# A change to a kernel

A Trainium2 kernel in Tile. Each change is traced through the code before it is run; then its result is given, and at the end why.

## The inputs

From the reference program:

~~~python
D_MODEL = 1024
BATCH = 1
SEQ = 1024
DEPTH = 1
CHUNK = 64
PLE_DIM = 256
N_MIXERS = 3
LN_EPS = 1e-5
DEEPNORM_ALPHA = (2 * DEPTH) ** 0.25
DEEPNORM_BETA = (8 * DEPTH) ** -0.25
A_HEADS = 4
A_DK = D_MODEL // 8
A_DV = D_MODEL // 4
A_CONV = 4
B_HEADS = 4
B_DK = D_MODEL // 8
B_DV = D_MODEL // 4
B_RANK = 16
B_TAU = 16.0
C_EXPAND = 128
C_HEADS = D_MODEL // C_EXPAND
C_DV = D_MODEL // C_HEADS
N_EXPERTS = 16
N_GROUPS = 4
EXPERTS_PER_GROUP = N_EXPERTS // N_GROUPS
TOP_K = 2
D_EXPERT = D_MODEL // 2
N_A = (DEPTH + N_MIXERS - 1) // N_MIXERS
N_B = (DEPTH + N_MIXERS - 2) // N_MIXERS
N_C = DEPTH // N_MIXERS
A_PROJ = 2 * A_HEADS * A_DK + 2 * A_HEADS * A_DV + 2 * A_HEADS
B_PROJ = 2 * B_HEADS * B_DK + 2 * B_HEADS * B_DV + B_RANK
C_PROJ = 2 * C_HEADS * C_EXPAND + 2 * C_HEADS * C_DV
kernel_name = 'hybrid_mlstm_gla_hgrn2_moe_trunk'
~~~

The reference program's inputs, by name, type and shape:

~~~text
x: float32 [1, 1024, 1024]
p: float32 [1, 1, 1024, 256]
ln1_g: float32 [1, 1024]
ln1_b: float32 [1, 1024]
ln2_g: float32 [1, 1024]
ln2_b: float32 [1, 1024]
mlstm_w_in: float32 [1, 1024, 3080]
mlstm_conv: float32 [1, 4, 1024]
mlstm_gate_b: float32 [1, 8]
mlstm_norm_g: float32 [1, 1024]
mlstm_w_out: float32 [1, 1024, 1024]
gla_w_in: float32 [0, 1024, 3088]
gla_w_a2: float32 [0, 16, 512]
gla_b_a: float32 [0, 512]
gla_norm_g: float32 [0, 1024]
gla_w_out: float32 [0, 1024, 1024]
hgrn_w_in: float32 [0, 1024, 4096]
hgrn_lb: float32 [1, 1024]
hgrn_norm_g: float32 [0, 1024]
hgrn_w_out: float32 [0, 1024, 1024]
router_w: float32 [1024, 16]
router_b: float32 [16]
exp_w_gate: float32 [1, 16, 1024, 512]
exp_w_up: float32 [1, 16, 1024, 512]
exp_w_down: float32 [1, 16, 512, 1024]
ple_w_proj: float32 [1, 256, 1024]
ple_w_gate: float32 [1, 1024, 1024]
~~~

## The kernel

This version passes the check below. Parts that the changes do not touch are left out, as marked.

~~~python
import math
from contextlib import ExitStack
import numpy as np
import concourse.bacc as bacc
import concourse.bass as bass
import concourse.tile as tile
from concourse import mybir
from concourse.bass_utils import run_bass_kernel_spmd
F32 = mybir.dt.float32
F32R = mybir.dt.float32r
BF = mybir.dt.bfloat16
I32 = mybir.dt.int32
AF = mybir.ActivationFunctionType
ALU = mybir.AluOpType
AX = mybir.AxisListType
PSUM = bass.MemoryType.PSUM
DRAM = bass.MemoryType.DRAM
T = 1024
D = 1024
NT = T // 128
ND = D // 128
H = 4
DK = 128
DV = 256
NE = 16
DE = 512
NF = DE // 128
PLE = 256
EPS = 1e-5
ALPHA = 2.0 ** 0.25
KSCALE = DK ** -0.5
BIG = 1.0e38
# ... lines 33 to 38 stand in the diff
    def pool(name, bufs=1, **kw):
        return tc.tile_pool(name=name, bufs=bufs, **kw)
    def f32(ap):
        return ap.bitcast(F32)
    def split(hi, lo, src, eng=None):
        S.activation(hi, src, AF.Copy)
        (eng or V).tensor_tensor(lo, src, f32(hi), op=ALU.subtract)
    def product(ps, terms, start=True, stop=True):
        n = len(terms)
        for i, (a, b) in enumerate(terms):
            PE.matmul(ps, a, b, start=start and i == 0, stop=stop and i == n - 1)
    const = ctx.enter_context(pool("const"))
    dram = ctx.enter_context(tc.tile_pool(name="dram", bufs=1, space=DRAM))
# ... lines 52 to 54 left out
    x1_d = dram.tile([T, D], F32, name="x1_d")
    y_d = dram.tile([OVER + 128 * NOVER, D], F32, name="y_d")
    pp_d = dram.tile([T, D], F32, name="pp_d")
# ... lines 58 to 68 stand in the diff
    slot = rt.tile([128, 2, NT], I32, name="slot")
    wtk = rt.tile([128, 2, NT], F32, name="wtk")
    val = rt.tile([128, NE, NT], F32, name="val")
    slf = rt.tile([128, 2, NT], F32, name="slf")
    rid = rt.tile([128, NE], I32, name="rid")
    trips = rt.tile([128, 1], I32, name="trips")
    obase = rt.tile([128, NE], F32, name="obase")
    oend = rt.tile([128, NE], F32, name="oend")
    c16 = rt.tile([128, 2, NE], F32, name="c16")
    io16, io16r = c16[:, 0], c16[:, 1]
    slots1 = rt.tile([128, 192], BF, name="slots1")
    tokid = rt.tile([128, NT, 2], BF, name="tokid")
    pcol = rt.tile([128, 1], F32, name="pcol")
# ... lines 82 to 90 stand in the diff
        S.dma_start(tk0, io["tokid"])
        S.dma_start(rb, io["rb"].to_broadcast([128, NE]))
        V.tensor_copy(slots1, s192)
        V.tensor_copy(tokid, tk0)
        V.tensor_tensor(trb[:, 0], tri, ident, op=ALU.subtract)
        V.memset(trb[:, 1], 1.0)
    pw = ExitStack()
    with ExitStack() as pa:
        xpool = pa.enter_context(pool("xT"))
        wpool = pa.enter_context(pool("wA"))
        pmm = pa.enter_context(pool("pmm", bufs=3, space=PSUM))
        pr = ExitStack()
        rp = pr.enter_context(pool("rec", bufs=2, side="right"))
# ... lines 104 to 109 stand in the diff
            raw = wpool.tile([128, 1056], F32, name="xr", tag="wr", bufs=3)[:, :512]
            SP.dma_start(raw, io["xt"][half, k])
            split(XH[half][:, k], XL[half][:, k], raw)
        def load_w(src, n):
            raw = wpool.tile([128, 1056], F32, name="wr", tag="wr", bufs=3)[:, :n]
            SP.dma_start(raw, src)
            hi = wpool.tile([128, 1056], F32R, name="wh", tag="wh", bufs=4)[:, :n]
            lo = wpool.tile([128, 1056], F32R, name="wl", tag="wl", bufs=4)[:, :n]
            split(hi, lo, raw)
            return hi, lo
        QK = {}
        def qk_unit(u, first=False):
            wh, wl = load_w(io["wqk"][u], ND * 128)
# ... lines 123 to 127 left out
                ps = pmm.tile([128, 512], F32, name="mm")
# ... lines 129 to 158 left out
                ps = pmm.tile([128, 512], F32, name="mm")
# ... lines 160 to 171 left out
                ps = pmm.tile([128, 512], F32, name="mm")
# ... lines 173 to 195 left out
            pt = psm.tile([128, 128], F32, name="sm")
# ... lines 197 to 199 left out
            br = [pmm.tile([128, 512], F32, name="mm") for _ in range(2)]
# ... lines 201 to 212 left out
            wi = rp.tile([128, NT, 128], F32, name="wi", tag="wt", bufs=2)[:H]
# ... lines 214 to 216 left out
            pb = psm.tile([128, 128], F32, name="sm")
# ... lines 218 to 221 left out
            pa_ = psm.tile([128, 128], F32, name="sm")
# ... lines 223 to 225 left out
            pm = psm.tile([128, 128], F32, name="sm")
# ... lines 227 to 254 left out
                st = psm.tile([128, 128], F32, name="sm")
# ... lines 256 to 277 left out
                kn = psm.tile([128, 128], F32, name="sm")
# ... lines 279 to 310 left out
        for i in range(NOVER):
            SP.dma_start(y_d[OVER + 128 * i:OVER + 128 * i + 128], zt)
# ... lines 313 to 320 left out
                o_unit(h - 2)
        pr.close()
        wo = pw.enter_context(pool("wout", side="right", reuse_waits="tile"))
# ... lines 324 to 330 stand in the diff
        rd = wo.tile([128, H, NT], F32, name="rd")
        V.scalar_tensor_tensor(rd, den, -1.0, den, op0=ALU.mult, op1=ALU.max)
        V.tensor_tensor(rd, rd, flo, op=ALU.max)
        V.reciprocal(rd, rd)
        V.tensor_tensor(tmp, rd, rd, op=ALU.mult)
        V.tensor_tensor(tmp, tmp, ssq, op=ALU.mult)
        S.activation(tmp, tmp, AF.Sqrt, bias=epsc, scale=1.0 / DV)
        V.reciprocal(tmp, tmp)
        V.tensor_tensor(hs, rd, tmp, op=ALU.mult)
        WH, WL = [], []
        def load_wout(k):
            raw = wpool.tile([128, 1056], F32, name="wr", tag="wr", bufs=3)[:, :D]
            SP.dma_start(raw, io["wout"][:, k])
# ... lines 344 to 354 left out
        def transposed(p, hi, lo, tagbase):
# ... lines 356 to 359 left out
                    pt = ptr.tile([128, 4, 128], F32R, name="tr")
# ... lines 361 to 368 left out
            return res
        def mixed(t):
            nm = yp.tile([128, H, DV], F32, name="nm")
            sg = yp.tile([128, H, DV], F32, name="sgm")
            SP.dma_start(nm, num_d[t])
            SP.dma_start(sg, sig_d[t])
# ... lines 375 to 378 left out
            yl = yp.tile([128, D], F32R, name="yl")
            split(yh, yl, nm.rearrange("p h e -> p (h e)"), G)
            return transposed(yp, yh, yl, "yt")
# ... lines 382 to 388 stand in the diff
        b1 = op.tile([128, D], F32, name="b1", bufs=1)
        rr = op.tile([128, ND, NE], F32, name="rr", bufs=1)
        RW = op.tile([128, ND, 2, NE], F32R, name="RW", bufs=1)
        RZ = op.tile([128, ND, 2, NE], F32R, name="RZ", bufs=1)
        st2 = op.tile([32, NE], F32, name="st2", bufs=1)
        S.dma_start(g1, io["ln1_g"].to_broadcast([128, D]))
        S.dma_start(b1, io["ln1_b"].to_broadcast([128, D]))
        S.dma_start(rr, io["rw"])
        S.dma_start(st2, io["st2"])
        split(RW[:, :, 0], RW[:, :, 1], rr)
        V.tensor_copy(RZ[:, :, 0], f32(RW[:, :, 0]))
        V.tensor_scalar(RZ[:, :, 1], rr, 0.0, None, op0=ALU.mult)
        def project(t, yt, ps, n):
# ... lines 402 to 429 left out
            pl = prt.tile([128, 512], F32, name="pl")
# ... lines 431 to 442 left out
                ps = pmm.tile([128, 512], F32, name="mm")
# ... lines 444 to 456 left out
        for k in range(2):
            raw = op.tile([128, D], F32, name="wor", tag="xres", bufs=2)
            SP.dma_start(raw, io["ppw"][:, k])
            split(PH[:, k], PL[:, k], raw)
        for t in range(NT):
            praw = op.tile([128, 2, 128], F32, name="praw")
            SP.dma_start(praw, io["pt"][t])
            pth = op.tile([128, 2, 128], F32R, name="pth")
            ptl = op.tile([128, 2, 128], F32R, name="ptl")
            split(pth, ptl, praw)
            po = op.tile([128, D], F32, name="po")
            for n in range(2):
                ps = pmm.tile([128, 512], F32, name="mm")
                ns = slice(512 * n, 512 * n + 512)
                for k in range(2):
                    product(ps, [(pth[:, k], PH[:, k, ns]), (pth[:, k], PL[:, k, ns]),
# ... lines 473 to 626 stand in the diff
            for c in range(NT):
                PE.matmul(pi[:width, :2], e[:, c], tokid[:, c], start=c == 0, stop=c == NT - 1)
            idx = mp.tile([128, 1], I32, name="idx", bufs=4)
            idf = mp.tile([128, 2], F32, name="idf", bufs=4)
            V.tensor_copy(idf[:width], pi[:width, :2])
            V.tensor_tensor(idx[:width], idf[:width, 0:1], idf[:width, 1:2], op=ALU.add)
            return idx
        def gather_x(idx, n):
            xg = mp.tile([128, D], F32, name="xg", tag="xg")
            G.indirect_dma_start(out=xg[:n], out_offset=None, in_=x1_d,
                                 in_offset=bass.IndirectOffsetOnAxis(ap=idx[:n, :1], axis=0))
            xh = mp.tile([128, D], F32R, name="xh", bufs=1)
            xl = mp.tile([128, D], F32R, name="xl", bufs=1)
            split(xh[:n], xl[:n], xg[:n])
            return xh, xl
# ... lines 642 to 646 left out
                    pt = ptr.tile([128, 4, 128], F32R, name="tr")
# ... lines 648 to 656 left out
        def tr_mini(hi, lo, nk, name):
            dst = mp.tile([128, nk, 128], F32R, name=name, bufs=1)
            for q in range(nk // 4):
                pt = ptr.tile([128, 4, 128], F32R, name="tr")
                for k in range(4):
                    kk = 4 * q + k
                    for i, src in enumerate((hi, lo)):
                        PE.transpose(pt[:, k, 64 * i:64 * i + 64], src[:64, 128 * kk:128 * kk + 128],
                                     identr[:64, :64])
                (S.activation(dst[:, 4 * q:4 * q + 4], f32(pt), AF.Copy) if q % 2 == 0 else
                 V.tensor_copy(dst[:, 4 * q:4 * q + 4], f32(pt)))
            return dst
        def first_full(x, w):
            ps = pmm.tile([128, 512], F32, name="mm")
            xh, xl = x
            for k in range(ND):
                wh, wl = w[k // 4]
                product(ps, [(xh[:, k], wh[:, k % 4]), (xh[:, k], wl[:, k % 4]),
                             (xl[:, k], wh[:, k % 4])], k == 0, k == ND - 1)
            return ps
        def first_mini(x, w):
            ps = pmm.tile([128, 512], F32, name="mm")
            for k in range(ND):
                wh, wl = w[k // 4]
                product(ps, [(x[:, k], wh[:, k % 4]), (x[:, k], wl[:, k % 4])], k == 0, k == ND - 1)
            return ps
        def fold(ps, dst):
            t = mp.tile([64, 512], F32, name="fold", bufs=1)
            S.activation(t, ps[64:], AF.Copy)
            V.tensor_tensor(dst, ps[:64], t, op=ALU.add)
        def hidden(g, u, n):
            sg = mp.tile([128, DE], F32, name="sg", bufs=1)
            S.activation(sg[:n], g[:n], AF.Silu)
            V.tensor_tensor(sg[:n], sg[:n], u[:n], op=ALU.mult)
            hh = mp.tile([128, DE], F32R, name="hh", bufs=1)
            hl = mp.tile([128, DE], F32R, name="hl", bufs=1)
            split(hh[:n], hl[:n], sg[:n])
            return hh, hl
        def full_out(h, w, dst):
            hh, hl = h
            yo = mp.tile([128, D], F32, name="yo")
            for n in range(2):
                ps = pmm.tile([128, 512], F32, name="mm")
                ns = slice(512 * n, 512 * n + 512)
                for k in range(NF):
                    wh, wl = w[k // 2]
                    product(ps, [(hh[:, k], wh[:, k % 2, ns]), (hh[:, k], wl[:, k % 2, ns]),
                                 (hl[:, k], wh[:, k % 2, ns])], k == 0, k == NF - 1)
                S.activation(yo[:, ns], ps, AF.Copy)
            dst(yo)
        def mini_out(h, w, dst):
            yo = mp.tile([128, D], F32, name="yo")
            for n in range(2):
                ps = pmm.tile([128, 512], F32, name="mm")
                ns = slice(512 * n, 512 * n + 512)
                for k in range(NF):
                    wh, wl = w[k // 2]
                    product(ps, [(h[:, k], wh[:, k % 2, ns]), (h[:, k], wl[:, k % 2, ns])],
                            k == 0, k == NF - 1)
# ... lines 716 to 762 stand in the diff
            ev = SP.value_load(rid[0:1, r:r + 1], min_val=0, max_val=NE - 1)
            def fetch(raw, m, half):
                SP.dma_start(raw, W3[m][bass.ds(ev, 1), half].rearrange("o p f -> (o p) f"))
            FETCH[r] = fetch
        def mark(r):
            width = 192 if mini(r) else 128
            e = mp.tile([128, NT, 192], BF, name="e")
            for c in range(NT):
                V.tensor_scalar(e[:, c, :width], slots1[:, :width], val[:, r, c:c + 1], None, op0=ALU.is_equal)
            EM[r] = e
        def locate(r):
            e = EM[r]
            i0 = find_tokens(e[:, :, :128], 128)
            X[r] = gather_x(i0, 128)
            if mini(r):
                IDX[r] = find_tokens(e[:, :, 128:192], 64)
        def turn(r):
            X[r] = tr_full(*X[r], ND, "xt")
            if mini(r):
                XM[r] = gather_x(IDX[r], 64)
        def turn_mini(r):
            if mini(r):
                XM[r] = tr_mini(*XM[r], ND, "xm")
        def ffirst(r, m, w):
            return first_full(X[r], w)
        def mfirst(r, m, w, name):
            if not mini(r):
                return None
# ... lines 791 to 807 stand in the diff
        for r in range(NE):
            if r < last:
                fetcher(r + 1)
                turn(r + 1)
# ... lines 812 to 822 stand in the diff
                g = first_full(X[r + 1], WG[r + 1])
            hf = tr_full(*hf, NF, "ht")
            if mini(r):
                hm = tr_mini(*hidden(gm, um, 64), NF, "hm")
            if r < last:
# ... lines 828 to 868 stand in the diff
            mv = op.tile([128, 4], F32, name="mv")
            V.bn_aggr(mv[:, 0:2], bs)
            S.activation(mv[:, 2:3], mv[:, 1:2], AF.Sqrt, bias=epsc)
            V.reciprocal(mv[:, 2:3], mv[:, 2:3])
            V.scalar_tensor_tensor(mv[:, 3:4], mv[:, 0:1], -1.0, mv[:, 2:3], op0=ALU.mult, op1=ALU.mult)
# ... lines 874 to 882 stand in the diff
                for q in range(2):
                    pt = ptr.tile([128, 4, 128], F32R, name="tr")
                    for k in range(4):
                        kk = 4 * q + k
                        PE.transpose(pt[:, k], src[:, 128 * kk:128 * kk + 128], identr)
                    if i == 0:
                        S.activation(dst[:, 4 * q:4 * q + 4], f32(pt), AF.Copy)
# ... lines 890 to 907 stand in the diff
    c = lambda a: np.ascontiguousarray(np.asarray(a), dtype=np.float32)
    x2 = c(x)[0]
    w = c(mlstm_w_in)[0]
    kp = lambda a: a.reshape(ND, 128, a.shape[1]).transpose(1, 0, 2)
    nqk = H * DK
    d = {}
    d["x"] = x2
    d["xt"] = x2.reshape(2, 512, ND, 128).transpose(0, 2, 3, 1)
    wq = [w[:, i * 128 + j * nqk:][:, :128] for i in range(H) for j in range(2)]
    d["wqk"] = np.stack([kp(a).reshape(128, ND * 128) for a in wq])
# ... lines 918 to 932 left out
    d["cm"] = np.stack([np.eye(128), low, np.where(low, 0.0, 1.0e5)], axis=1)
    d["sel"] = np.eye(H)[:, :, None] * np.ones(128)
    iota = np.arange(NE)
    d["c16"] = np.stack([iota, NE - iota])[None]
    d["pcol"] = i[:, None]
    d["s192"] = np.arange(1, 193)[None]
    d["tokid"] = np.stack([np.ones((128, 1)) * 128 * np.arange(NT), i[:, None] * np.ones(NT)], axis=2)
    d["rb"] = c(router_b)[None]
    up = lambda a: a.reshape(NE, 2, ND // 2, 128, DE).transpose(0, 1, 3, 2, 4).reshape(NE, 2, 128, -1)
    d["eg"], d["eu"] = up(c(exp_w_gate)[0]), up(c(exp_w_up)[0])
# ... lines 943 to 949 stand in the diff
    io = {n: nc.dram_tensor(n, s, F32, kind="ExternalInput").ap() for n, s in shapes.items()}
    out = nc.dram_tensor("out", (T, D), F32, kind="ExternalOutput").ap()
    with tile.TileContext(nc, schedule_with_timeline_sim=True) as tc, ExitStack() as ctx:
        trunk(ctx, tc, io, out)
def kernel(**inputs):
    arrays = _layout(**inputs)
    nc = bacc.Bacc("TRN2", target_bir_lowering=False, num_devices=1)
    _build(nc, {n: a.shape for n, a in arrays.items()})
    r = run_bass_kernel_spmd(nc, [arrays], core_ids=[0])
    return r.results[0]["out"].reshape(1, T, D)
~~~

## The check

Each version is built for the chip and then run in the instruction-level simulator with its race detector on. The run must end, and the outputs must be finite and agree with the reference within bounds. A version can fail by a data race, a semaphore race, a deadlock, NaN or inf, wrong values, a read of memory that it has not written, or a refusal by the build. The simulator fills memory that was never written with NaN and refuses most reads of bytes that still belong to an earlier tile. Tile gives a tile its slot at its first write; tiles of one tag take their slots in the order in which the code first writes them, while other ready work may be reordered; a deadlock over slots is found when the kernel is built. The race detector takes semaphore waits and drains, with what follows from them, as order. Queue order serves between TensorE's matmuls and transposes, except in the row-tile case below; on another engine it does not order a compute instruction's write after an earlier compute instruction's read, whatever the distance. It also counts as data races, when nothing orders them, two engines on one PSUM bank and 32-partition quadrant, reads included; two matmuls from different row tiles of one tiling mode into one bank and quadrant; and two Pool instructions in which different Q7 cores both read or both write the same 16 partitions, the cores being counted from each operand's start partition. A wait on an engine's compute instruction covers its earlier compute instructions. Most reads of SBUF or PSUM bytes last written under another tensor's name are refused, padding included.

## Change 1, to the kernel above

~~~diff
--- before.py
+++ after.py
@@ -33,6 +33,7 @@
 NMINI = 9
 OVER = 128 * NE + 64 * NMINI
 NOVER = 16
+POOL_SHARE = 4
 def trunk(ctx, tc, io, out):
     nc = tc.nc
     V, S, G, PE, SP = nc.vector, nc.scalar, nc.gpsimd, nc.tensor, nc.sync
@@ -58,11 +59,8 @@
     cm = const.tile([128, 3, 128], F32, name="cm")
     ident, tri, mpos = cm[:, 0], cm[:, 1], cm[:, 2]
     identr = const.tile([128, 128], F32R, name="identr")
-    sel = const.tile([H, H, 128], F32, name="sel")
     onec = const.tile([128, 4], F32, name="onec")
     epsc = const.tile([128, 1], F32, name="epsc")
-    taps = const.tile([128, 2 * H, 4], F32, name="taps")
-    gbias = const.tile([128, 2 * H], F32, name="gbias")
     SPC = const.tile([128, H, NT, 4], F32, name="spc")
     den, ssq, hs, flo = (SPC[:, :, :, i] for i in range(4))
     rt = const
@@ -82,9 +80,12 @@
     trb = rt.tile([128, 2, 128], BF, name="trb")
     rb = rt.tile([128, NE], F32, name="rb")
     LG = rt.tile([128, NT, NE], F32, name="LG")
+    cur = rt.tile([128, 2], F32, name="cur")
+    AB = rt.tile([128, NT, NE], BF, name="AB")
+    ACC = rt.tile([128, NT + 1, NE], BF, name="ACC")
     def routing_constants(p):
-        s192 = p.tile([128, 192], F32, name="s192", bufs=1)
-        tk0 = p.tile([128, NT, 2], F32, name="tk0", bufs=1)
+        s192 = p.tile([128, 1056], F32, name="s192", tag="wr", bufs=3)[:, :192]
+        tk0 = p.tile([128, 1056], F32, name="tk0", tag="wr", bufs=3)[:, :2 * NT].rearrange("p (c i) -> p c i", c=NT)
         S.dma_start(c16, io["c16"].to_broadcast([128, 2, NE]))
         S.dma_start(pcol, io["pcol"])
         S.dma_start(s192, io["s192"].to_broadcast([128, 192]))
@@ -104,6 +105,9 @@
         psm = pr.enter_context(pool("psm", bufs=2, space=PSUM, side="right"))
         pnu = pr.enter_context(pool("pnu", bufs=2, space=PSUM, side="right"))
         puu = pr.enter_context(pool("puu", bufs=1, space=PSUM, side="right"))
+        sel = rp.tile([H, H, 128], F32, name="sel", bufs=1)
+        taps = rp.tile([128, 2 * H, 4], F32, name="taps", bufs=1)
+        gbias = rp.tile([128, 2 * H], F32, name="gbias", bufs=1)
         XH = [xpool.tile([128, ND, 512], F32R, name=f"xh{i}") for i in range(2)]
         XL = [xpool.tile([128, ND, 512], F32R, name=f"xl{i}") for i in range(2)]
         def load_x(half, k):
@@ -324,7 +328,7 @@
         yp = pw.enter_context(pool("yp", side="right", reuse_waits="tile"))
         ptr = pw.enter_context(pool("ptr2", bufs=4, space=PSUM, side="right", reuse_waits="tile"))
         prt = pw.enter_context(pool("prt2", bufs=1, space=PSUM, side="right", reuse_waits="tile"))
-        routing_constants(wo)
+        routing_constants(wpool)
         ng = wo.tile([128, ND], F32, name="ng")
         S.dma_start(ng, io["ng"])
         tmp = wo.tile([128, H, NT], F32, name="tmp")
@@ -382,7 +386,6 @@
         o_unit(3)
         yt = mixed(0)
     with ExitStack() as pb_:
-        rw = pb_.enter_context(pool("route", reuse_waits="tile"))
         op = pb_.enter_context(pool("outp", bufs=2, reuse_waits="tile"))
         pmm = pb_.enter_context(pool("pmm2", bufs=3, space=PSUM, reuse_waits="tile"))
         g1 = op.tile([128, D], F32, name="g1", bufs=1)
@@ -473,154 +476,29 @@
                                  (ptl[:, k], PH[:, k, ns])], k == 0, k == 1)
                 S.activation(po[:, ns], ps, AF.Copy)
             SP.dma_start(pp_d[128 * t:128 * t + 128], po)
-        n = [0]
-        def r3(dt=F32):
-            n[0] += 1
-            return rw.tile([128, NT, NE], dt, name=f"r{n[0]}")
-        def r2(w=NT):
-            n[0] += 1
-            return rw.tile([128, w], F32, name=f"s{n[0]}")
-        def over(a, k=NE):
-            return a[:, :, None].to_broadcast([128, NT, k])
-        def per_e(a):
-            return a[:, None, :].to_broadcast([128, NT, NE])
-        tt = V.tensor_tensor
-        mx, sm = r2(), r2()
-        sc, sel_ = r3(), r3()
-        V.tensor_reduce(mx, LG, axis=AX.X, op=ALU.max)
-        tt(sc, LG, over(mx), op=ALU.subtract)
-        S.activation(sc, sc, AF.Exp)
-        V.tensor_reduce(sm, sc, axis=AX.X, op=ALU.add)
-        V.reciprocal(sm, sm)
-        tt(sc, sc, over(sm), op=ALU.mult)
-        tt(sel_, sc, per_e(rb), op=ALU.add)
-        s4 = sel_.rearrange("p c (g i) -> p (c g) i", i=4)
-        gmx, gmn = (rw.tile([128, NT * 4, 2], F32, name=nn) for nn in ("gmx", "gmn"))
-        tt(gmx, s4[:, :, 0:4:2], s4[:, :, 1:4:2], op=ALU.max)
-        tt(gmn, s4[:, :, 0:4:2], s4[:, :, 1:4:2], op=ALU.min)
-        t1, t2 = (rw.tile([128, NT, 4], F32, name=nn) for nn in ("t1", "t2"))
-        flat = lambda a: a.rearrange("p c g -> p (c g)")
-        tt(flat(t1), gmx[:, :, 0], gmx[:, :, 1], op=ALU.min)
-        tt(flat(t2), gmn[:, :, 0], gmn[:, :, 1], op=ALU.max)
-        tt(t1, t1, t2, op=ALU.max)
-        tt(flat(t2), gmx[:, :, 0], gmx[:, :, 1], op=ALU.max)
-        tt(t1, t2, t1, op=ALU.add)
-        bm = r2()
-        def first_max(a, k):
-            n[0] += 1
-            o = rw.tile([128, NT, k], F32, name=f"oh{n[0]}")
-            V.tensor_reduce(bm, a, axis=AX.X, op=ALU.max)
-            tt(o, a, over(bm, k), op=ALU.is_equal)
-            tt(o, o, io16r[:, None, :k].to_broadcast([128, NT, k]), op=ALU.mult)
-            V.tensor_reduce(bm, o, axis=AX.X, op=ALU.max)
-            tt(o, o, over(bm, k), op=ALU.is_equal)
-            return o
-        og = first_max(t1, 4)
-        og16 = og[:, :, :, None].to_broadcast([128, NT, 4, 4])
-        four = lambda a: a.rearrange("p c (g i) -> p c g i", i=4)
-        msk = r3()
-        V.tensor_copy(four(msk), og16)
-        tt(sel_, sel_, msk, op=ALU.mult)
-        V.tensor_scalar(msk, msk, 1.0, BIG, op0=ALU.subtract, op1=ALU.mult)
-        tt(sel_, sel_, msk, op=ALU.add)
-        oh1 = first_max(sel_, NE)
-        V.scalar_tensor_tensor(flat(sel_), flat(oh1), -3.0 * BIG, flat(sel_), op0=ALU.mult, op1=ALU.add)
-        oh2 = first_max(sel_, NE)
-        ab = r3(BF)
-        tt(ab, oh1, oh2, op=ALU.add)
-        pref = prt.tile([128, 512], F32, name="pl")[:, :NT * NE].rearrange("p (c e) -> p c e", c=NT)
-        cntp = ptr.tile([128, 512], F32, name="tr")[:, :NE]
-        acc = rw.tile([128, NT + 1, NE], BF, name="acc")
-        V.memset(acc[:, 0], 0.0)
-        for c in range(NT):
-            tt(acc[:, c + 1], acc[:, c], ab[:, c], op=ALU.add)
-        PE.matmul(flat(pref), trb[:, 0], flat(ab), start=True, stop=False)
-        PE.matmul(flat(pref), trb[:, 1], flat(acc[:, :NT]), start=False, stop=True)
-        PE.matmul(cntp, trb[:, 1], acc[:, NT], start=True, stop=True)
-        scr = r3()
-        for k, oh in enumerate((oh1, oh2)):
-            tt(scr, sc, oh, op=ALU.mult)
-            V.tensor_reduce(wtk[:, k], scr, axis=AX.X, op=ALU.add)
-        den_ = r2()
-        tt(den_, wtk[:, 0], wtk[:, 1], op=ALU.add)
-        V.reciprocal(den_, den_)
-        tt(wtk, wtk, den_[:, None, :].to_broadcast([128, 2, NT]), op=ALU.mult)
-        cnt, key, rank, cap, base, ob = (r2(NE) for _ in range(6))
-        V.tensor_copy(cnt, cntp)
-        V.scalar_tensor_tensor(key, cnt, 16.0, io16r, op0=ALU.mult, op1=ALU.add)
-        big = rw.tile([128, NE, NE], F32, name="big")
-        rows = lambda a: a[:, :, None].to_broadcast([128, NE, NE])
-        cols = lambda a: a[:, None, :].to_broadcast([128, NE, NE])
-        tt(big, cols(key), rows(key), op=ALU.is_gt)
-        V.tensor_reduce(rank, big, axis=AX.X, op=ALU.add)
-        tt(big, cols(rank), rows(io16), op=ALU.is_equal)
-        tt(big, big, cols(io16), op=ALU.mult)
-        idr = r2(NE)
-        V.tensor_reduce(idr, big, axis=AX.X, op=ALU.add)
-        V.tensor_copy(rid, idr)
-        V.tensor_scalar(cap, rank, float(NMINI), 64.0, op0=ALU.is_lt, op1=ALU.mult)
-        V.tensor_scalar(cap, cap, 128.0, None, op0=ALU.add)
-        V.tensor_scalar(base, rank, float(NMINI), 64.0, op0=ALU.min, op1=ALU.mult)
-        V.scalar_tensor_tensor(base, rank, 128.0, base, op0=ALU.mult, op1=ALU.add)
-        exc = r2(NE)
-        tt(exc, cnt, cap, op=ALU.subtract)
-        ob8 = rw.tile([128, NE, 8], F32, name="ob8")
-        thr = rw.tile([128, 8], F32, name="thr")
-        V.tensor_scalar(thr, io16[:, :8], 128.0, None, op0=ALU.mult)
-        tt(ob8, exc[:, :, None].to_broadcast([128, NE, 8]), thr[:, None, :].to_broadcast([128, NE, 8]),
-           op=ALU.is_gt)
-        V.tensor_reduce(ob, ob8, axis=AX.X, op=ALU.add)
-        zero16 = r2(NE)
-        V.memset(zero16, 0.0)
-        V.tensor_tensor_scan(oend, ob, zero16, 0.0, op0=ALU.add, op1=ALU.add)
-        tt(obase, oend, ob, op=ALU.subtract)
-        V.tensor_copy(trips, oend[:, NE - 1:NE])
-        osl, dlt = r2(NE), r2(NE)
-        V.scalar_tensor_tensor(osl, obase, 128.0, cap, op0=ALU.mult, op1=ALU.subtract)
-        V.tensor_scalar(osl, osl, float(OVER), None, op0=ALU.add)
-        tt(dlt, base, osl, op=ALU.subtract)
-        fit, smat = r3(), r3()
-        tt(fit, pref, per_e(cap), op=ALU.is_lt)
-        tt(smat, pref, per_e(osl), op=ALU.add)
-        tt(scr, fit, per_e(dlt), op=ALU.mult)
-        tt(smat, smat, scr, op=ALU.add)
-        v1 = r3()
-        V.scalar_tensor_tensor(flat(v1), flat(pref), 1.0, flat(fit), op0=ALU.add, op1=ALU.mult)
-        vk = rw.tile([128, NE, NT], F32, name="vk")
-        va = rw.tile([128, 2, NT], F32, name="va")
-        rk = r2()
-        for k, oh in enumerate((oh1, oh2)):
-            tt(scr, smat, oh, op=ALU.mult)
-            V.tensor_reduce(slf[:, k], scr, axis=AX.X, op=ALU.add)
-            tt(scr, v1, oh, op=ALU.mult)
-            V.tensor_reduce(va[:, k], scr, axis=AX.X, op=ALU.add)
-            tt(scr, oh, per_e(rank), op=ALU.mult)
-            V.tensor_reduce(rk, scr, axis=AX.X, op=ALU.add)
-            o = vk if k == 0 else big[:, :, :NT]
-            tt(o, rk[:, None, :].to_broadcast([128, NE, NT]), io16[:, :, None].to_broadcast([128, NE, NT]),
-               op=ALU.is_equal)
-            tt(o, o, va[:, k, None, :].to_broadcast([128, NE, NT]), op=ALU.mult)
-        tt(val, vk, big[:, :, :NT], op=ALU.add)
-        V.tensor_copy(slot, slf)
     pw.close()
     with ExitStack() as pe_:
-        wp = pe_.enter_context(pool("moew", bufs=6))
-        mp = pe_.enter_context(pool("moe", bufs=2))
-        pmm = pe_.enter_context(pool("pmm3", bufs=4, space=PSUM))
-        ptr = pe_.enter_context(pool("ptr3", bufs=3, space=PSUM))
-        pix = pe_.enter_context(pool("pix3", bufs=1, space=PSUM))
-        def split_piece(raw, shape):
-            hi = wp.tile([128, 2048], F32R, name="whi")
-            lo = wp.tile([128, 2048], F32R, name="wlo")
-            split(hi, lo, raw)
+        wp = pe_.enter_context(pool("moew", bufs=6, reuse_waits="tile"))
+        pm_ = ExitStack()
+        mp = pm_.enter_context(pool("moe", bufs=2, side="right", reuse_waits="tile"))
+        pmm = pe_.enter_context(pool("pmm3", bufs=4, space=PSUM, reuse_waits="tile"))
+        ptr = pe_.enter_context(pool("ptr3", bufs=3, space=PSUM, reuse_waits="tile"))
+        pix = pe_.enter_context(pool("pix3", bufs=1, space=PSUM, reuse_waits="tile"))
+        pieces = [0]
+        def new_piece():
+            return (wp.tile([128, 2048], F32R, name="whi"), wp.tile([128, 2048], F32R, name="wlo"))
+        def split_piece(raw, shape, into=None):
+            hi, lo = into or new_piece()
+            pieces[0] += 1
+            split(hi, lo, raw, G if pieces[0] % POOL_SHARE == 0 else V)
             a, b = shape
             return (hi.rearrange("p (a b) -> p a b", a=a), lo.rearrange("p (a b) -> p a b", a=a))
-        def load_part(fetch, m):
+        def load_part(fetch, m, into=(None, None)):
             res = []
             for half in range(2):
                 raw = wp.tile([128, 2048], F32, name="wraw", bufs=4)
                 fetch(raw, m, half)
-                res.append(split_piece(raw, (4, 512) if m < 2 else (2, D)))
+                res.append(split_piece(raw, (4, 512) if m < 2 else (2, D), into[half]))
             return res
         def find_tokens(e, width):
             pi = pix.tile([128, 512], F32, name="pi")
@@ -716,47 +594,6 @@
                 fold(ps, yo[:64, ns])
             dst(yo)
         W3 = (io["eg"], io["eu"], io["ed"])
-        cur = rt.tile([128, 2], F32, name="cur")
-        V.memset(cur, 0.0)
-        V.memset(cur[:, 0:1], float(OVER - 1))
-        n_over = nc.values_load(trips[0:1, 0:1], min_val=0, max_val=NOVER)
-        with tc.For_i(0, n_over):
-            ohb = mp.tile([128, 2, NE], F32, name="ohb", bufs=1)
-            V.tensor_scalar(ohb[:, 0], obase, cur[:, 1:2], None, op0=ALU.is_le)
-            V.tensor_scalar(ohb[:, 1], oend, cur[:, 1:2], None, op0=ALU.is_gt)
-            V.tensor_tensor(ohb[:, 0], ohb[:, 0], ohb[:, 1], op=ALU.mult)
-            V.tensor_tensor(ohb[:, 0], ohb[:, 0], io16, op=ALU.mult)
-            ef = mp.tile([128, 4], F32, name="ef", bufs=1)
-            V.tensor_reduce(ef[:, 0:1], ohb[:, 0], axis=AX.X, op=ALU.add)
-            wi = mp.tile([128, 4], I32, name="wi", bufs=1)
-            for j in range(2):
-                V.tensor_scalar(ef[:, 1:2], ef[:, 0:1], 2.0, float(j), op0=ALU.mult, op1=ALU.add)
-                V.scalar_tensor_tensor(wi[:, j:j + 1], ef[:, 1:2], 128.0, pcol, op0=ALU.mult, op1=ALU.add)
-            V.scalar_tensor_tensor(wi[:, 2:3], cur[:, 0:1], 1.0, pcol, op0=ALU.add, op1=ALU.add)
-            sv = mp.tile([128, 2, NT], F32, name="sv", bufs=1)
-            V.tensor_scalar(sv, slf, cur[:, 0:1], None, op0=ALU.subtract)
-            V.tensor_scalar(sv, sv, 0.0, 129.0, op0=ALU.max, op1=ALU.min)
-            svb = mp.tile([128, 2, NT], BF, name="svb", bufs=1)
-            V.tensor_copy(svb, sv)
-            e2 = mp.tile([128, 2, NT, 128], BF, name="e2", tag="xg")
-            for k in range(2):
-                V.tensor_tensor(e2[:, k], slots1[:, None, :128].to_broadcast([128, NT, 128]),
-                                svb[:, k, :, None].to_broadcast([128, NT, 128]), op=ALU.is_equal)
-            V.tensor_tensor(e2[:, 0], e2[:, 0], e2[:, 1], op=ALU.add)
-            idx = find_tokens(e2[:, 0], 128)
-            x = tr_full(*gather_x(idx, 128), ND, "xt")
-            def fetch(raw, m, half):
-                src = W3[m].rearrange("e i p f -> (e i p) f")
-                G.indirect_dma_start(out=raw, out_offset=None, in_=src,
-                                     in_offset=bass.IndirectOffsetOnAxis(ap=wi[:, half:half + 1], axis=0))
-            g = first_full(x, load_part(fetch, 0))
-            u = first_full(x, load_part(fetch, 1))
-            h = tr_full(*hidden(g, u, 128), NF, "ht")
-            full_out(h, load_part(fetch, 2), lambda yo: G.indirect_dma_start(
-                out=y_d, out_offset=bass.IndirectOffsetOnAxis(ap=wi[:, 2:3], axis=0),
-                in_=yo, in_offset=None))
-            V.tensor_scalar(cur[:, 0:1], cur[:, 0:1], 128.0, None, op0=ALU.add)
-            V.tensor_scalar(cur[:, 1:2], cur[:, 1:2], 1.0, None, op0=ALU.add)
         FETCH, IDX, X, XM, WG, WU, WD, EM = ({} for _ in range(8))
         mini = lambda r: r < NMINI
         def fetcher(r):
@@ -791,17 +628,198 @@
             s_ = mp.tile([64, DE], F32, name=name, bufs=1)
             fold(first_mini(XM[r], w), s_)
             return s_
+        def embed_part(i):
+            res = []
+            for j in range(2):
+                raw = wp.tile([128, 2048], F32, name="wraw", bufs=4)
+                SP.dma_start(raw, io["pgw"][2 * i + j])
+                res.append(split_piece(raw, (2, D)))
+            return res
         last = NE - 1
-        base = lambda r: 128 * r + 64 * min(r, NMINI)
+        first_slot = lambda r: 128 * r + 64 * min(r, NMINI)
+        space = [mp.tile([128, D], F32, name="yo") for _ in range(2)]
+        used = [0, 0]
+        def carve(*shape):
+            n = math.prod(shape)
+            j = 0 if used[0] + n <= D else 1
+            v = space[j][:, used[j]:used[j] + n]
+            used[j] += n
+            assert used[j] <= D
+            if len(shape) == 2:
+                v = v.rearrange("p (a b) -> p a b", a=shape[0])
+            return v
+        r3 = lambda: carve(NT, NE)
+        r2 = lambda w=NT: carve(w)
+        def over(a, k=NE):
+            return a[:, :, None].to_broadcast([128, NT, k])
+        def per_e(a):
+            return a[:, None, :].to_broadcast([128, NT, NE])
+        tt = V.tensor_tensor
+        mx, sm = r2(), r2()
+        sc, sel_ = r3(), r3()
+        V.tensor_reduce(mx, LG, axis=AX.X, op=ALU.max)
+        tt(sc, LG, over(mx), op=ALU.subtract)
+        S.activation(sc, sc, AF.Exp)
+        V.tensor_reduce(sm, sc, axis=AX.X, op=ALU.add)
+        V.reciprocal(sm, sm)
+        tt(sc, sc, over(sm), op=ALU.mult)
+        tt(sel_, sc, per_e(rb), op=ALU.add)
+        s4 = sel_.rearrange("p c (g i) -> p (c g) i", i=4)
+        gmx, gmn = carve(NT * 4, 2), carve(NT * 4, 2)
+        tt(gmx, s4[:, :, 0:4:2], s4[:, :, 1:4:2], op=ALU.max)
+        tt(gmn, s4[:, :, 0:4:2], s4[:, :, 1:4:2], op=ALU.min)
+        t1, t2 = carve(NT, 4), carve(NT, 4)
+        flat = lambda a: a.rearrange("p c g -> p (c g)")
+        tt(flat(t1), gmx[:, :, 0], gmx[:, :, 1], op=ALU.min)
+        tt(flat(t2), gmn[:, :, 0], gmn[:, :, 1], op=ALU.max)
+        tt(t1, t1, t2, op=ALU.max)
+        tt(flat(t2), gmx[:, :, 0], gmx[:, :, 1], op=ALU.max)
+        tt(t1, t2, t1, op=ALU.add)
+        bm = r2()
+        def first_max(a, k):
+            o = carve(NT, k)
+            V.tensor_reduce(bm, a, axis=AX.X, op=ALU.max)
+            tt(o, a, over(bm, k), op=ALU.is_equal)
+            tt(o, o, io16r[:, None, :k].to_broadcast([128, NT, k]), op=ALU.mult)
+            V.tensor_reduce(bm, o, axis=AX.X, op=ALU.max)
+            tt(o, o, over(bm, k), op=ALU.is_equal)
+            return o
+        og = first_max(t1, 4)
+        og16 = og[:, :, :, None].to_broadcast([128, NT, 4, 4])
+        four = lambda a: a.rearrange("p c (g i) -> p c g i", i=4)
+        msk = r3()
+        V.tensor_copy(four(msk), og16)
+        tt(sel_, sel_, msk, op=ALU.mult)
+        V.tensor_scalar(msk, msk, 1.0, BIG, op0=ALU.subtract, op1=ALU.mult)
+        tt(sel_, sel_, msk, op=ALU.add)
+        oh1 = first_max(sel_, NE)
+        V.scalar_tensor_tensor(flat(sel_), flat(oh1), -3.0 * BIG, flat(sel_), op0=ALU.mult, op1=ALU.add)
+        oh2 = first_max(sel_, NE)
+        ab = AB
+        tt(ab, oh1, oh2, op=ALU.add)
+        pref = pix.tile([128, 512], F32, name="pi")[:, :NT * NE].rearrange("p (c e) -> p c e", c=NT)
+        cntp = pmm.tile([128, 512], F32, name="mm")[:, :NE]
+        acc = ACC
+        V.memset(acc[:, 0], 0.0)
+        for c in range(NT):
+            tt(acc[:, c + 1], acc[:, c], ab[:, c], op=ALU.add)
+        PE.matmul(flat(pref), trb[:, 0], flat(ab), start=True, stop=False)
+        PE.matmul(flat(pref), trb[:, 1], flat(acc[:, :NT]), start=False, stop=True)
+        PE.matmul(cntp, trb[:, 1], acc[:, NT], start=True, stop=True)
+        scr = r3()
+        for k, oh in enumerate((oh1, oh2)):
+            tt(scr, sc, oh, op=ALU.mult)
+            V.tensor_reduce(wtk[:, k], scr, axis=AX.X, op=ALU.add)
+        den_ = r2()
+        tt(den_, wtk[:, 0], wtk[:, 1], op=ALU.add)
+        V.reciprocal(den_, den_)
+        tt(wtk, wtk, den_[:, None, :].to_broadcast([128, 2, NT]), op=ALU.mult)
+        cnt, key, rank, cap, base, ob = (r2(NE) for _ in range(6))
+        V.tensor_copy(cnt, cntp)
+        V.scalar_tensor_tensor(key, cnt, 16.0, io16r, op0=ALU.mult, op1=ALU.add)
+        big = carve(NE, NE)
+        rows = lambda a: a[:, :, None].to_broadcast([128, NE, NE])
+        cols = lambda a: a[:, None, :].to_broadcast([128, NE, NE])
+        tt(big, cols(key), rows(key), op=ALU.is_gt)
+        V.tensor_reduce(rank, big, axis=AX.X, op=ALU.add)
+        tt(big, cols(rank), rows(io16), op=ALU.is_equal)
+        tt(big, big, cols(io16), op=ALU.mult)
+        idr = r2(NE)
+        V.tensor_reduce(idr, big, axis=AX.X, op=ALU.add)
+        V.tensor_copy(rid, idr)
         fetcher(0)
+        WG[0] = load_part(FETCH[0], 0)
+        V.tensor_scalar(cap, rank, float(NMINI), 64.0, op0=ALU.is_lt, op1=ALU.mult)
+        V.tensor_scalar(cap, cap, 128.0, None, op0=ALU.add)
+        V.tensor_scalar(base, rank, float(NMINI), 64.0, op0=ALU.min, op1=ALU.mult)
+        V.scalar_tensor_tensor(base, rank, 128.0, base, op0=ALU.mult, op1=ALU.add)
+        exc = r2(NE)
+        tt(exc, cnt, cap, op=ALU.subtract)
+        ob8 = carve(NE, 8)
+        thr = carve(8)
+        V.tensor_scalar(thr, io16[:, :8], 128.0, None, op0=ALU.mult)
+        tt(ob8, exc[:, :, None].to_broadcast([128, NE, 8]), thr[:, None, :].to_broadcast([128, NE, 8]),
+           op=ALU.is_gt)
+        V.tensor_reduce(ob, ob8, axis=AX.X, op=ALU.add)
+        zero16 = r2(NE)
+        V.memset(zero16, 0.0)
+        V.tensor_tensor_scan(oend, ob, zero16, 0.0, op0=ALU.add, op1=ALU.add)
+        tt(obase, oend, ob, op=ALU.subtract)
+        V.tensor_copy(trips, oend[:, NE - 1:NE])
+        osl, dlt = r2(NE), r2(NE)
+        V.scalar_tensor_tensor(osl, obase, 128.0, cap, op0=ALU.mult, op1=ALU.subtract)
+        V.tensor_scalar(osl, osl, float(OVER), None, op0=ALU.add)
+        tt(dlt, base, osl, op=ALU.subtract)
+        fit, smat = r3(), sel_
+        tt(fit, pref, per_e(cap), op=ALU.is_lt)
+        tt(smat, pref, per_e(osl), op=ALU.add)
+        tt(scr, fit, per_e(dlt), op=ALU.mult)
+        tt(smat, smat, scr, op=ALU.add)
+        v1 = msk
+        V.scalar_tensor_tensor(flat(v1), flat(pref), 1.0, flat(fit), op0=ALU.add, op1=ALU.mult)
+        vk = carve(NE, NT)
+        va = carve(2, NT)
+        rk = r2()
+        for k, oh in enumerate((oh1, oh2)):
+            tt(scr, smat, oh, op=ALU.mult)
+            V.tensor_reduce(slf[:, k], scr, axis=AX.X, op=ALU.add)
+            tt(scr, v1, oh, op=ALU.mult)
+            V.tensor_reduce(va[:, k], scr, axis=AX.X, op=ALU.add)
+            tt(scr, oh, per_e(rank), op=ALU.mult)
+            V.tensor_reduce(rk, scr, axis=AX.X, op=ALU.add)
+            o = vk if k == 0 else big[:, :, :NT]
+            tt(o, rk[:, None, :].to_broadcast([128, NE, NT]), io16[:, :, None].to_broadcast([128, NE, NT]),
+               op=ALU.is_equal)
+            tt(o, o, va[:, k, None, :].to_broadcast([128, NE, NT]), op=ALU.mult)
+        tt(val, vk, big[:, :, :NT], op=ALU.add)
+        V.tensor_copy(slot, slf)
+        V.memset(cur, 0.0)
+        V.memset(cur[:, 0:1], float(OVER - 1))
         mark(0)
         locate(0)
-        WG[0] = load_part(FETCH[0], 0)
         turn(0)
-        WD_next = None
         WU[0] = load_part(FETCH[0], 1)
         mark(1)
         turn_mini(0)
+        n_over = nc.values_load(trips[0:1, 0:1], min_val=0, max_val=NOVER)
+        with tc.For_i(0, n_over):
+            ohb = mp.tile([128, 2, NE], F32, name="ohb", bufs=1)
+            V.tensor_scalar(ohb[:, 0], obase, cur[:, 1:2], None, op0=ALU.is_le)
+            V.tensor_scalar(ohb[:, 1], oend, cur[:, 1:2], None, op0=ALU.is_gt)
+            V.tensor_tensor(ohb[:, 0], ohb[:, 0], ohb[:, 1], op=ALU.mult)
+            V.tensor_tensor(ohb[:, 0], ohb[:, 0], io16, op=ALU.mult)
+            ef = mp.tile([128, 4], F32, name="ef", bufs=1)
+            V.tensor_reduce(ef[:, 0:1], ohb[:, 0], axis=AX.X, op=ALU.add)
+            wi = mp.tile([128, 4], I32, name="wi", bufs=1)
+            for j in range(2):
+                V.tensor_scalar(ef[:, 1:2], ef[:, 0:1], 2.0, float(j), op0=ALU.mult, op1=ALU.add)
+                V.scalar_tensor_tensor(wi[:, j:j + 1], ef[:, 1:2], 128.0, pcol, op0=ALU.mult, op1=ALU.add)
+            V.scalar_tensor_tensor(wi[:, 2:3], cur[:, 0:1], 1.0, pcol, op0=ALU.add, op1=ALU.add)
+            sv = mp.tile([128, 2, NT], F32, name="sv", bufs=1)
+            V.tensor_scalar(sv, slf, cur[:, 0:1], None, op0=ALU.subtract)
+            V.tensor_scalar(sv, sv, 0.0, 129.0, op0=ALU.max, op1=ALU.min)
+            svb = mp.tile([128, 2, NT], BF, name="svb", bufs=1)
+            V.tensor_copy(svb, sv)
+            e2 = mp.tile([128, 2, NT, 128], BF, name="e2", tag="xg")
+            for k in range(2):
+                V.tensor_tensor(e2[:, k], slots1[:, None, :128].to_broadcast([128, NT, 128]),
+                                svb[:, k, :, None].to_broadcast([128, NT, 128]), op=ALU.is_equal)
+            V.tensor_tensor(e2[:, 0], e2[:, 0], e2[:, 1], op=ALU.add)
+            idx = find_tokens(e2[:, 0], 128)
+            x = tr_full(*gather_x(idx, 128), ND, "xt")
+            def fetch(raw, m, half):
+                src = W3[m].rearrange("e i p f -> (e i p) f")
+                G.indirect_dma_start(out=raw, out_offset=None, in_=src,
+                                     in_offset=bass.IndirectOffsetOnAxis(ap=wi[:, half:half + 1], axis=0))
+            own = [new_piece() for _ in range(2)]
+            g = first_full(x, load_part(fetch, 0, own))
+            u = first_full(x, load_part(fetch, 1, own))
+            h = tr_full(*hidden(g, u, 128), NF, "ht")
+            full_out(h, load_part(fetch, 2, own), lambda yo: G.indirect_dma_start(
+                out=y_d, out_offset=bass.IndirectOffsetOnAxis(ap=wi[:, 2:3], axis=0),
+                in_=yo, in_offset=None))
+            V.tensor_scalar(cur[:, 0:1], cur[:, 0:1], 128.0, None, op0=ALU.add)
+            V.tensor_scalar(cur[:, 1:2], cur[:, 1:2], 1.0, None, op0=ALU.add)
         locate(1)
         g = first_full(X[0], WG[0])
         gm = mfirst(0, 0, WG[0], "gs")
@@ -812,11 +830,9 @@
             u = first_full(X[r], WU[r])
             hf = hidden(g, u, 128)
             um = mfirst(r, 1, WU[r], "us")
-            if r < last:
-                WG[r + 1] = load_part(FETCH[r + 1], 0)
+            WG[r + 1] = load_part(FETCH[r + 1], 0) if r < last else embed_part(0)
             WD[r] = load_part(FETCH[r], 2)
-            if r < last:
-                WU[r + 1] = load_part(FETCH[r + 1], 1)
+            WU[r + 1] = load_part(FETCH[r + 1], 1) if r < last else embed_part(1)
             if r + 2 < NE:
                 mark(r + 2)
             if r < last:
@@ -828,41 +844,30 @@
                 turn_mini(r + 1)
             if r + 2 < NE:
                 locate(r + 2)
-            b0 = base(r)
+            b0 = first_slot(r)
             full_out(hf, WD[r], lambda yo: SP.dma_start(y_d[b0:b0 + 128], yo))
             if r < last:
                 gm = mfirst(r + 1, 0, WG[r + 1], "gs")
             if mini(r):
                 mini_out(hm, WD[r], lambda yo: SP.dma_start(y_d[b0 + 128:b0 + 192], yo[:64]))
-    with ExitStack() as pf_:
-        wo = pf_.enter_context(pool("pgw", reuse_waits="tile"))
-        op = pf_.enter_context(pool("fin", bufs=2, reuse_waits="tile"))
-        pmm = pf_.enter_context(pool("pmm4", bufs=4, space=PSUM))
-        ptr = pf_.enter_context(pool("ptr4", bufs=4, space=PSUM))
-        WH = wo.tile([128, ND, D], F32R, name="WH")
-        WL = wo.tile([128, ND, D], F32R, name="WL")
-        g2 = wo.tile([128, D], F32, name="g2")
-        b2 = wo.tile([128, D], F32, name="b2")
+        pm_.close()
+        op = pe_.enter_context(pool("fin", bufs=2, side="right", reuse_waits="tile"))
+        WE = WG[NE] + WU[NE]
+        g2 = op.tile([128, D], F32, name="g2", bufs=1)
+        b2 = op.tile([128, D], F32, name="b2", bufs=1)
         S.dma_start(g2, io["ln2_g"].to_broadcast([128, D]))
         S.dma_start(b2, io["ln2_b"].to_broadcast([128, D]))
-        for k in range(ND):
-            raw = wo.tile([128, D], F32, name="wor", bufs=2)
-            SP.dma_start(raw, io["pgw"][:, k])
-            split(WH[:, k], WL[:, k], raw)
-        for t in range(NT):
+        def norm2(t):
             ts = slice(128 * t, 128 * t + 128)
-            y0 = op.tile([128, D], F32, name="y0")
-            y1 = op.tile([128, D], F32, name="y1")
-            for k, y in enumerate((y0, y1)):
-                G.indirect_dma_start(out=y, out_offset=None, in_=y_d,
+            y = [op.tile([128, D], F32, name=f"y{k}") for k in range(2)]
+            for k in range(2):
+                G.indirect_dma_start(out=y[k], out_offset=None, in_=y_d,
                                      in_offset=bass.IndirectOffsetOnAxis(ap=slot[:, k, t:t + 1], axis=0))
             z = op.tile([128, D], F32, name="z")
-            pp = op.tile([128, D], F32, name="pp")
             SP.dma_start(z, x1_d[ts])
-            SP.dma_start(pp, pp_d[ts])
-            V.tensor_scalar(z, z, ALPHA, None, op0=ALU.mult)
-            for k, y in enumerate((y0, y1)):
-                V.scalar_tensor_tensor(z, y, wtk[:, k, t:t + 1], z, op0=ALU.mult, op1=ALU.add)
+            S.activation(z, z, AF.Copy, scale=ALPHA)
+            for k in range(2):
+                V.scalar_tensor_tensor(z, y[k], wtk[:, k, t:t + 1], z, op0=ALU.mult, op1=ALU.add)
             bs = op.tile([128, 2, 6], F32, name="bs")
             for n in range(2):
                 V.bn_stats(bs[:, n], z[:, 512 * n:512 * n + 512])
@@ -874,9 +879,11 @@
             S.activation(z, z, AF.Identity, bias=mv[:, 3:4], scale=mv[:, 2:3])
             V.tensor_tensor(z, z, g2, op=ALU.mult)
             V.tensor_tensor(z, z, b2, op=ALU.add)
-            xh = op.tile([128, D], F32R, name="xh")
-            xl = op.tile([128, D], F32R, name="xl")
+            xh = op.tile([128, D], F32R, name="xh", bufs=1)
+            xl = op.tile([128, D], F32R, name="xl", bufs=1)
             split(xh, xl, z, G)
+            return z, xh, xl
+        def turn2(xh, xl):
             res = []
             for i, src in enumerate((xh, xl)):
                 dst = op.tile([128, ND, 128], F32R, name=f"x2t{i}")
@@ -890,18 +897,30 @@
                     else:
                         V.tensor_copy(dst[:, 4 * q:4 * q + 4], f32(pt))
                 res.append(dst)
-            xth, xtl = res
-            so = op.tile([128, D], F32, name="so")
+            return res
+        z, *x2 = norm2(0)
+        x2t = turn2(*x2)
+        for t in range(NT):
+            ts = slice(128 * t, 128 * t + 128)
+            if t + 1 < NT:
+                zn, *x2 = norm2(t + 1)
+            pp = op.tile([128, D], F32, name="pp")
+            SP.dma_start(pp, pp_d[ts])
+            so = op.tile([128, D], F32, name="so", bufs=1)
             for n in range(2):
                 ns = slice(512 * n, 512 * n + 512)
                 ps = pmm.tile([128, 512], F32, name="mm")
                 for k in range(ND):
-                    product(ps, [(xth[:, k], WH[:, k, ns]), (xth[:, k], WL[:, k, ns]),
-                                 (xtl[:, k], WH[:, k, ns])], k == 0, k == ND - 1)
+                    wh, wl = WE[k // 2]
+                    product(ps, [(x2t[0][:, k], wh[:, k % 2, ns]), (x2t[0][:, k], wl[:, k % 2, ns]),
+                                 (x2t[1][:, k], wh[:, k % 2, ns])], k == 0, k == ND - 1)
                 S.activation(so[:, ns], ps, AF.Sigmoid)
                 V.tensor_tensor(so[:, ns], so[:, ns], pp[:, ns], op=ALU.mult)
                 V.tensor_tensor(so[:, ns], so[:, ns], z[:, ns], op=ALU.add)
+                if n == 0 and t + 1 < NT:
+                    x2tn = turn2(*x2)
             SP.dma_start(out[ts], so)
+            z, x2t = zn, x2tn
 def _layout(x, p, ln1_g, ln1_b, ln2_g, ln2_b, mlstm_w_in, mlstm_conv, mlstm_gate_b, mlstm_norm_g,
             mlstm_w_out, router_w, router_b, exp_w_gate, exp_w_up, exp_w_down, ple_w_proj,
             ple_w_gate, **unused):
@@ -943,7 +962,7 @@
     d["ed"] = c(exp_w_down)[0].reshape(NE, 2, NF // 2, 128, D).transpose(0, 1, 3, 2, 4).reshape(NE, 2, 128, -1)
     d["pt"] = c(p)[0, 0].reshape(NT, 128, 2, 128).transpose(0, 3, 2, 1)
     d["ppw"] = c(ple_w_proj)[0].reshape(2, 128, D).transpose(1, 0, 2)
-    d["pgw"] = kp(c(ple_w_gate)[0])
+    d["pgw"] = c(ple_w_gate)[0].reshape(4, 2, 128, D).transpose(0, 2, 1, 3).reshape(4, 128, 2 * D)
     d["st2"] = np.concatenate([np.eye(NE), np.eye(NE)])
     return {k: np.ascontiguousarray(v, dtype=np.float32) for k, v in d.items()}
 def _build(nc, shapes):
~~~

### Trace

1. The diff, hunk by hunk.
 - Constants: `POOL_SHARE = 4`.
 - `sel`, `taps`, `gbias` leave `const` and become `rp` tiles with `bufs=1`.
 - `AB`, `ACC` join `const`, `cur` merely moving.
 - `s192` and `tk0` become slices of `wpool` tag `wr`, and the call becomes `routing_constants(wpool)`.
 - The `route` pool goes.
 - Routing moves into the MoE block, carved from two `yo` tiles. `pref` uses tag `pi` and `cntp` tag `mm`.
 - MoE pools gain `reuse_waits`. `mp` goes to the right side under its own stack `pm_`.
 - `split_piece` alternates V and G and accepts `into`.
 - The overflow `For_i` moves after expert 0's prefetch and uses two `own` pieces.
 - `embed_part` loads the final gate weights into `whi`/`wlo`.
 - The final phase runs in pool `fin`, pipelined as `norm2`/`turn2`.
 - `pgw` gets a new layout.

2. Do `sel`, `taps`, `gbias` have a writer after creation and no use after `pr.close()`? The printed lines before their new place hold no access to them. Their loads and uses lie in left-out lines, which cannot be judged. `o_unit(3)` runs after the close and its body is left out. The shapes (8 columns for two gates of four heads, four taps per q/k unit, a head selector) suit the recurrence, not the output gate.

3. `routing_constants(wpool)`: is `wpool` still open? `load_wout` takes `wr` tiles from it later, so yes. `s192` writes and reads 192 columns of its own tile. `tk0` writes `2 * NT` = 16 columns viewed as [128, 8, 2] and reads the same 16. Two of three `wr` slots are held until the two `V.tensor_copy` reads. The earlier `wr` tiles are read by their own splits, so no cycle forms.

4. Does the carving fit, without two live values on the same columns? Space 0: `mx`, `sm` 16; `sc`, `sel_` 272; `gmx`, `gmn` 400; `t1`, `t2` 464; `bm` 472; `og` 504; `msk` 632; `oh1` 760; `oh2` 888; `scr` 1016; `den_` 1024. The test is `used[0] + n <= D`, so `den_` fits exactly. Space 1: six 16s 96; `big` 352; `idr` 368; `exc` 384; `ob8` 512; `thr` 520; `zero16` 536; `osl`, `dlt` 568; `fit` 696; `vk` 824; `va` 840; `rk` 848. No columns are shared.

5. The two deliberate aliases are `smat = sel_` and `v1 = msk`. The last reader of `sel_` is `first_max(sel_, NE)` giving `oh2`; `tt(smat, pref, per_e(osl), op=ALU.add)` then rewrites all 128 columns. `msk` was last read when added to `sel_`; `v1` rewrites it whole. Both are ordinary dependencies inside one tile, under one name. Every carved value is written before it is read: `zero16` by memset, `rank` by the reduce, `thr` from `io16`.

6. Slots of `yo`: `mp` has 2, and `space` holds both. The next `yo` is in the loop's `full_out`, after `tt(val, ...)`, the last user. `mark`, `locate` and `turn` use no `yo`, so nothing waits in a circle.

7. PSUM. `pref` takes the only `pi` slot until `v1`; the first `find_tokens` is in `locate(0)`, written later. `cntp` is in a separate `mm` tile, so its start flag clears a different bank. `pref` opens with `start=True` and continues with `stop=True`; each whole bank is its own. V reads `pref` alone from PSUM, its other operand being SBUF, which meets that page's one-PSUM-input rule. Banks: 4 + 3 + 1 = 8.

8. Weight pieces, six slots per tag. Before the loop `WG[0]` holds 2 and `WU[0]` 2; `own` takes the remaining 2. Each trip loads m = 0, 1, 2 into those same two. The second split overwrites `own` after `first_full` for `g` read it, a tracked write after read. After the loop: at r = 0 `WG[1]` replaces `WG[0]`, read by `g` and `gm`; `WD[0]` takes the `own` slots; `WU[1]` replaces `WU[0]`, read by `u` and `um`. A middle trip r = 8 repeats this. At r = 15 `WG[16]` replaces `WG[15]`, `WD[15]` replaces `WD[14]`, `WU[16]` replaces `WU[15]`; all readers precede. `wraw` has 4 and each is freed by its split.

9. Other tiles live across `For_i`: `X[0]` in `xt`, `XM[0]` in `xm`, and `e` of expert 1. The loop takes one `xt`, `xg` and `idx`, and neither `e` nor `xm`. The body of `tr_full` is left out, but the main loop's `turn(r + 1)` is written while `X[r]` is still to be read by `first_full(X[r], WU[r])`, or was just read, so a second slot is consistent. Both pre-loop `xg` tiles end in their splits.

10. `fetcher(0)` now loads `ev` before the loop, and `load_part(FETCH[0], 2)` uses it afterwards. Does the register survive? The loop's own `fetch` runs on G with `wi` and loads no SP value; keeping `ev` alive is the register allocation's task. The Trainium skill does not say more; a small risk stays.

11. G in `split_piece`: pieces 4, 8, 12 and so on. Operands `lo`, `src`, `f32(hi)` are SBUF from partition 0, so each Q7 core keeps to its own partitions and the Trainium skill's GPSIMD page's bar on PSUM does not touch them. The raw fetch and the ACT write of `hi` are cross-engine dependencies, waited on by semaphores.

12. Space: `const` loses 2048 + 128 + 32 bytes and gains 544, `cur` merely moving. `fin`: g2, b2 8 KiB; y0, y1 16; z 8; xh, xl 8; x2t0, x2t1 16; pp 8; so 4: 68 KiB plus small tiles. `moew` is 128 KiB. With about 5 KiB of constants this is some 201 KiB of the roughly 208 usable. `pm_.close()` frees the right side first. `moe` itself does not grow.

13. Final weights: `pgw[2*i + j]` holds rows of k = 2(2i+j) and the next, as the reshape (4, 2, 128, D) transposed to (4, 128, 2, D) gives. `WE[k // 2]` with `k % 2` picks the same for k = 0, 5 and 7. `WE` has four pairs.

14. Pipeline: t = 0 has z(0), x2t(0), then `norm2(1)` takes the second `z`. `xh` (one slot) was read by `turn2(0)`. `turn2(1)` follows n = 0 and takes the second `x2t` slots. At t = 3, z(4) replaces z(2), last read by the adds of t = 2. At t = 7 nothing new is made, and `zn` still exists for the closing assignment. The single `so` waits for its output DMA.

15. Names: `base` is now an AP, and rows use `first_slot`. `wtk`, `slot`, `slf`, `obase`, `oend` are all written before their readers. `S.activation(z, z, AF.Copy, scale=ALPHA)` gives the same scaling.

16. Weighing: no fault found. The riskiest new access is the `own` pieces beside the prefetched `WG[0]` and `WU[0]`, closed by `bufs=6` and `own = [new_piece() for _ in range(2)]`. Residual doubt lies in left-out uses of the moved `rp` constants and in `ev` across the loop. The forecast is that it should pass.

Verdict before the run: it passes the check (chance of passing: 82 in 100).

### Result

The version passed the check.

## Why change 1 passed

A near version deadlocked:

~~~text
DeadlockException: Deadlock detected!
Tile e_7111 (needed by I-7112, InstTensorScalarPtr from kernel.py::607) is waiting for a slot of tag 'e' (without tag= or offset=, a tile's tag is its name) of pool 'moe' (bufs=2); all of that tag's slots are held by e_6291, e_6781.
Tile whi_6420 (needed by I-6335, BassTileLoopBlock from kernel.py::784) is waiting for a slot of tag 'whi' (without tag= or offset=, a tile's tag is its name) of pool 'moew' (bufs=6); only 4 of that tag's slots are held (by whi_6152, whi_6158, whi_6281, whi_6287), but this control-flow block can't start until as many are free as its body uses.
[cut]
~~~

From that version to this one:

~~~diff
--- before.py
+++ after.py
@@ -486,17 +486,18 @@
         pix = pe_.enter_context(pool("pix3", bufs=1, space=PSUM, reuse_waits="tile"))
         pieces = [0]
-        def split_piece(raw, shape):
-            hi = wp.tile([128, 2048], F32R, name="whi")
-            lo = wp.tile([128, 2048], F32R, name="wlo")
+        def new_piece():
+            return (wp.tile([128, 2048], F32R, name="whi"), wp.tile([128, 2048], F32R, name="wlo"))
+        def split_piece(raw, shape, into=None):
+            hi, lo = into or new_piece()
             pieces[0] += 1
             split(hi, lo, raw, G if pieces[0] % POOL_SHARE == 0 else V)
             a, b = shape
             return (hi.rearrange("p (a b) -> p a b", a=a), lo.rearrange("p (a b) -> p a b", a=a))
-        def load_part(fetch, m):
+        def load_part(fetch, m, into=(None, None)):
             res = []
             for half in range(2):
                 raw = wp.tile([128, 2048], F32, name="wraw", bufs=4)
                 fetch(raw, m, half)
-                res.append(split_piece(raw, (4, 512) if m < 2 else (2, D)))
+                res.append(split_piece(raw, (4, 512) if m < 2 else (2, D), into[half]))
             return res
         def find_tokens(e, width):
@@ -811,8 +812,9 @@
                 G.indirect_dma_start(out=raw, out_offset=None, in_=src,
                                      in_offset=bass.IndirectOffsetOnAxis(ap=wi[:, half:half + 1], axis=0))
-            g = first_full(x, load_part(fetch, 0))
-            u = first_full(x, load_part(fetch, 1))
+            own = [new_piece() for _ in range(2)]
+            g = first_full(x, load_part(fetch, 0, own))
+            u = first_full(x, load_part(fetch, 1, own))
             h = tr_full(*hidden(g, u, 128), NF, "ht")
-            full_out(h, load_part(fetch, 2), lambda yo: G.indirect_dma_start(
+            full_out(h, load_part(fetch, 2, own), lambda yo: G.indirect_dma_start(
                 out=y_d, out_offset=bass.IndirectOffsetOnAxis(ap=wi[:, 2:3], axis=0),
                 in_=yo, in_offset=None))
~~~

The tightest point is tag `whi` of `moew` (`bufs=6`) at `tc.For_i(0, n_over)`. Before the loop `WG[0]` and `WU[0]` each hold two pieces. Both stay live across it, since `first_full(X[0], WG[0])` and the `WU[0]` matmuls come afterwards. That leaves two slots.

The deciding rule comes from the message: a control-flow block "can't start until as many are free as its body uses". In the near version three `load_part` calls of two halves each made six `whi` tiles in the body. The message shows four slots held (`whi_6152`, `whi_6158`, `whi_6281`, `whi_6287`), so two were free and the block could not start. By their ids these are likely the pieces of `WG[0]` and `WU[0]`.

The `e` wait is likely a consequence. `e_6291` is probably `mark(1)`'s tile, whose reader `locate(1)` is written after the loop. The message is cut, so this part is not certain.

Here `own = [new_piece() for _ in range(2)]`, passed as `into`, lets all three loads rewrite the same two pieces. The body then needs two, and 4 + 2 = 6 fits. Each rewrite follows the reads of the previous weights through tracked dependencies.

On a chip. No chip run of this version is shown, and a pass in the simulator leaves that open.

The trace in hindsight. Step 8 decided it: four held pieces plus two `own` pieces in six slots. It did not state the rule that the whole block waits for its body's slots, which is what makes that count binding. Its pairing of slots after the loop (`WG[1]` for `WG[0]`, `WD[0]` for `own`) is not supported: `WG[1]` is written before `WD[0]` and may take the freed `own` slots; the count of six is the same.

Step 9 is false in "The loop takes one `xt`, `xg` and `idx`": `e2` carries `tag="xg"` and `gather_x` makes another, so the body makes two `xg` tiles. Both fit, because `moe` has `bufs=2` and the two earlier `xg` tiles end in their splits.

Steps 2 and 9 rested partly on left-out lines, and step 10 on a guess about the register. The pass settles those doubts for the build and the simulator: the moved `rp` constants, `tr_full`'s tile and `ev` across the loop.

To carry over. When prefetched tiles are made to live across a Tile control-flow block, count for each tag the slots held at its start by tiles that the body does not use, plus the tiles its body uses (at most `bufs`: this body makes six `wraw` tiles with `bufs=4`, and it passed), against `bufs`; the block cannot start piecemeal.
